# A change to a kernel

A Trainium2 kernel in raw Bass. Each change is traced through the code before it is run; then its result is given, and at the end why.

## The inputs

From the reference program:

~~~python
D_MODEL = 1024
BATCH = 1
SEQ = 512
DEPTH = 2
N_META = 16
S5_WIDTH = 512
S5_GROUP = 16
S5_GROUPS = S5_WIDTH // S5_GROUP
S5_STATE = 64
DT_MIN = 1e-3
DT_MAX = 1e-1
LRU_WIDTH = 512
LRU_HEADS = 8
LRU_HEAD_DIM = LRU_WIDTH // LRU_HEADS
CONV_WIDTH = 4
LRU_C = 8.0
N_BRANCH = 2
D_IN = S5_WIDTH + 2 * LRU_WIDTH + N_BRANCH * D_MODEL
DENSE_FF = 3 * D_MODEL
N_EXPERTS = 8
TOP_K = 2
EXPERT_FF = 3 * D_MODEL // 2
MOE_BLOCK = 256
N_DENSE = (DEPTH + 1) // 2
N_MOE = DEPTH // 2
EPS = 1e-6
kernel_name = "hybrid_s5_rglru_gated_moe_trunk"
~~~

The reference program's inputs, by name, type and shape:

~~~text
x: float32 [1, 512, 1024]
meta_tokens: float32 [16, 1024]
mix_norm: float32 [2, 1024]
w_in: float32 [2, 1024, 3584]
merge_bias: float32 [2, 2048]
s5_lambda_re: float32 [2, 32, 64]
s5_lambda_im: float32 [2, 32, 64]
s5_log_dt: float32 [2, 32]
s5_b_re: float32 [2, 32, 64, 16]
s5_b_im: float32 [2, 32, 64, 16]
s5_c_re: float32 [2, 32, 16, 64]
s5_c_im: float32 [2, 32, 16, 64]
s5_d: float32 [2, 512]
s5_w_glu: float32 [2, 512, 512]
s5_b_glu: float32 [2, 512]
s5_w_proj: float32 [2, 512, 1024]
lru_conv_w: float32 [2, 4, 512]
lru_conv_b: float32 [2, 512]
lru_w_rgate: float32 [2, 8, 64, 64]
lru_b_rgate: float32 [2, 512]
lru_w_igate: float32 [2, 8, 64, 64]
lru_b_igate: float32 [2, 512]
lru_lambda: float32 [2, 512]
lru_w_proj: float32 [2, 512, 1024]
w_out: float32 [2, 1024, 1024]
ffn_norm: float32 [2, 1024]
dense_w_gate: float32 [1, 1024, 3072]
dense_w_up: float32 [1, 1024, 3072]
dense_w_down: float32 [1, 3072, 1024]
router_w: float32 [1, 1024, 8]
router_b: float32 [1, 8]
moe_w_gate: float32 [1, 8, 1024, 1536]
moe_w_up: float32 [1, 8, 1024, 1536]
moe_w_down: float32 [1, 8, 1536, 1024]
final_norm: float32 [1024]
~~~

## The kernel

This version passes the check below. Parts that the changes do not touch are left out, as marked.

~~~python
from contextlib import ExitStack
import concourse.bass as bass
from concourse import mybir
F32 = mybir.dt.float32
F32R = mybir.dt.float32r
ALU = mybir.AluOpType
ACT = mybir.ActivationFunctionType
AX_X = mybir.AxisListType.X
P = 128
D = 1024
DK = D // P
META = 16
T = 512 + META
TH = T // 2
LAYERS = 2
W5 = 512
MT = W5 // P
GROUPS, GC, GS = 32, 16, 64
L = P // GC
NC = T // L
GB = 4
NB = GROUPS // GB
PADW = (2 * L - 1) * GC
TAPS = 400
SP2 = LAYERS * GROUPS
FF = 1536
FT = FF // P
EXPERTS = 8
TR = T - META
TOK = 128
TB = TR // TOK
AT0 = (0, META)
NT = (2, 2, 2, 1, 1, 1, 1, 1)
CAPS = tuple(n * TOK for n in NT)
BASE = tuple(sum(CAPS[:p]) for p in range(EXPERTS))
ORDER = (3, 0, 4, 1, 5, 2, 6, 7)
TILES = sum(NT)
BEFORE = tuple(sum(NT[r] for r in ORDER[:b]) for b in range(EXPERTS))
WIDE = sum(n == 2 for n in NT)
EXTRA = 4
SLOTS = (TILES + EXTRA) * TOK
ZROWS = 8
U32 = mybir.dt.uint32
EPS = 1e-6
LRU_C = 8.0
UNIT = 8 * P
RING = 3
HALVES = ((0, slice(0, UNIT // 2)), (1, slice(UNIT // 2, UNIT)))
U_IN = 28
U_GLU = 2
U_MIX = U_IN + U_GLU + 8 + 8
U_FF = 3 * FT
STEP = 6
UNITS = LAYERS * U_MIX + 2 * U_FF
U_MOE = 3 * FT
RAWS, WIDES = 9, 6
AHEAD = 4
HCOLS = 512
CH = FF // HCOLS
ACC_MIX, ACC_FF = 24, 16
# ... lines 61 to 65 left out
NCOL = _at
def build(nc, xT, W, cols_d, s5p, s5m, wg, rw, rb, fg, out, hs_d, u_d, y_d, xg_d, yg_d):
    ctx = ExitStack()
    with ctx:
        cursor = [16512]
        def region(nbytes):
            start = cursor[0]
            cursor[0] += (nbytes + 31) // 32 * 32
            return start
        def place(name, shape, dt=F32, at=None):
            n = 4
            for s in shape[1:]:
                n *= s
            if at is None:
                start = region(n)
            else:
                start = at[0]
                at[0] += (n + 31) // 32 * 32
                assert at[0] <= at[1], name
            return nc.alloc_sbuf_tensor_at(name, shape, dt, offset=start)
        def shared(nbytes):
            start = region(nbytes)
            return lambda: [start, start + nbytes]
        def sem(name):
            return ctx.enter_context(nc.semaphore(name))
        H = shared(4 * 2 * DK * T)
# ... lines 92 to 101 left out
        FFR = shared(4 * 2 * FT * T)
# ... lines 103 to 108 left out
        y2h = place("y2h", [P, MT, T], F32R, at=f)
        y2l = place("y2l", [P, MT, T], F32R, at=f)
        ybh = place("ybh", [P, MT, T], F32R, at=f)
        ybl = place("ybl", [P, MT, T], F32R, at=f)
        start = FFR()[0]
# ... lines 114 to 138 left out
        LR = shared(4 * (14 * T + T + 3 + 8))
# ... lines 140 to 156 left out
        UU = shared(4 * GROUPS * NC)
# ... lines 158 to 239 left out
        acc = ctx.enter_context(nc.psum_tensor("acc", [P, 2, 2, 512], F32))
        side = ctx.enter_context(nc.psum_tensor("side", [P, 4, 512], F32))
        def merge_sums(m):
            return (side[:, 0:2, :], side[:, 2:4, :]) if m % 2 else (acc[:, 0, :, :], acc[:, 1, :, :])
        side_free = [sem("side_free0"), sem("side_free1")]
        raw_landed = [[sem(f"raw_landed{i}_{h}") for h in range(2)] for i in range(RING)]
# ... lines 246 to 294 left out
        ZDMAS = SLOTS // P + EXTRA
        def col(name, layer, tile):
            at, n = COLS[name]
            return cols[:, at + layer * n + tile:at + layer * n + tile + 1]
        def use(u, more=0):
            return u % RING, u // RING + more
        def halves(x):
            return x.rearrange("p (b c) -> p b c", b=2)
        def live(l, x):
            return x[:, META:T] if l else halves(x)
        def summed(l, pair):
            return pair[:, 0, 0:TR] if l else pair[:, :, 0:TH]
        def perm(x):
            return x.rearrange("p j c -> p c j")
        def moe_sums(nt, t):
            return acc[:, t, :, :] if nt == 2 else acc[:, :, 1, :]
        def chunked(x):
            return x.rearrange("p (c j) -> p c j", j=L)
# ... lines 313 to 316 left out
        def moe_blocks():
            return [(b, BEFORE[b], NT[r], NT[ORDER[b + 1]] if b + 1 < EXPERTS else 0) for b, r in enumerate(ORDER)]
        def reach(eng, which, n):
            if not isinstance(n, int) or n > 0:
                eng.wait_ge(which, n)
        def hidden_at(tb, nt, c, t):
            return tb * 3 + (c * nt + t)
        hs_at_norm = [0, 8, 24, 32, 96]
        def slot_of(k):
            return divmod(k - 3, 3) if 3 <= k < 3 + 3 * NB else (None, None)
        KIND = [("u", m) for m in range(MT)]
# ... lines 328 to 350 left out
            def fetch(b, e, j):
                if j >= RAWS:
                    sp.wait_ge(wide_lo[(j - RAWS) % WIDES], b * (U_MOE // WIDES) + ((j - RAWS) // WIDES + 1))
                elif not isinstance(b, int) or b:
                    i = j + U_MOE - RAWS
                    sp.wait_ge(wide_lo[i % WIDES], b * (U_MOE // WIDES) + (i // WIDES + 1 - U_MOE // WIDES))
                sp.dma_start(mraw[j % RAWS][:, :], W[e * U_MOE + (UNITS + j), :, :]).then_inc(unit_landed[j % RAWS], 16)
# ... lines 358 to 373 left out
        def _(pool):
            g = nc.gpsimd
            chain = [0]
            def link(ins):
                chain[0] += 1
                ins.then_inc(pool_chain, 1)
                pool.wait_ge(pool_chain, chain[0])
            def tt(out, a, b, op):
                link(g.tensor_tensor(out, a, b, op))
# ... lines 383 to 397 left out
            def product(outr, outi, ar, ai, br, bi, x1=t1, x2=t2):
                tt(x1, ar, br, ALU.mult)
                tt(x2, ai, bi, ALU.mult)
                tt(x1, x1, x2, ALU.subtract)
                tt(x2, ar, bi, ALU.mult)
                tt(outi, ai, br, ALU.mult)
                tt(outi, outi, x2, ALU.add)
                link(g.tensor_copy(outr, x1))
# ... lines 406 to 418 left out
            for l in range(LAYERS):
# ... lines 420 to 437 left out
                for b in range(NB):
                    done = l * NB + b
                    gs = slice(l * GROUPS + b * GB, l * GROUPS + (b + 1) * GB)
                    v = lambda x: x.rearrange("p (g h) -> p g h", g=GB)
                    b1, braw, craw1, craw2 = (v(pbuf[:, b % 2, i, :]) for i in range(4))
# ... lines 443 to 513 left out
            def rows(d, at):
                return d[at:at + TOK, :] if isinstance(at, int) else d[bass.ds(at, TOK), :]
            def load(b, tb, nt, at):
                if b:
                    pool.wait_ge(xt_turned, tb)
                for t in range(nt):
                    pool.dma_start(xt[:, t, :], rows(xg_d, at + t * TOK)).then_inc(xt_landed[t], 16)
# ... lines 521 to 549 left out
        def _(act):
            a = nc.scalar
            chain = [0]
            def link(ins):
                chain[0] += 1
                ins.then_inc(act_chain, 1)
                act.wait_ge(act_chain, chain[0])
            def split_hi(u, more=0):
                if isinstance(u, int) and isinstance(more, int) and u + RING * more >= UNITS:
                    return
                s, n = use(u, more)
                if u >= RING:
                    act.wait_ge(unit_done[s], n)
                for h, cs in HALVES:
                    act.wait_ge(raw_landed[s][h], n * 16 + 16)
                    a.activation(wh[s][:, cs], raw[s][:, cs], ACT.Copy).then_inc(hi_ready[s], 1)
            def arrived(u, more=0):
                s, n = use(u, more)
                act.wait_ge(unit_done[s], n + 1)
            def square(i, m):
                if i == 0:
                    act.wait_ge(x_landed, 16 * DK)
                else:
                    act.wait_ge(hs_ready, hs_at_norm[i] - DK + m + 1)
                span = slice(META if i == 3 else 0, T)
                a.activation(hn[:, m, span], hs[:, m, span], ACT.Square).then_inc(sq_ready, 1)
            def norm(i):
                act.wait_ge(const_ready, 1)
                a.activation(warm[:, :], ones[:, 0:1], ACT.Sqrt)
                act.wait_ge(ss_ready, i + 1)
                a.activation(live(i == 3, rs[:, :]), summed(i == 3, side[:, 0:2, :]), ACT.Sqrt, scale=1.0 / D, bias=EPS)\
                    .then_inc(rms_ready, 1)
                if i == 3:
                    return
                for m in range(DK):
                    act.wait_ge(hn_ready, i * DK + m + 1)
                    a.activation(xh[:, m, :], hn[:, m, :], ACT.Copy).then_inc(xh_ready, 1)
# ... lines 587 to 601 left out
            def lru_out(l, q):
                for t in (2 * q, 2 * q + 1):
                    act.wait_ge(yb_ready, l * MT + t + 1)
                    a.activation(ybh[:, t, AT0[l]:T], gg[:, t, AT0[l]:T], ACT.Copy).then_inc(ybh_ready, 1)
            def gate_sigmoid(l, q):
                t, r = q // 2, q % 2
                act.wait_ge(gm_done, l * 8 + q + 1)
                act.wait_ge(u_out, 64 * (l + 1))
                dst = (ra, ii)[r]
                if t >= 2:
                    act.wait_ge(yb_ready, l * MT + 2)
                a.activation(halves(dst[:, t % 2, :]), side[:, 2:4, 0:TH], ACT.Sigmoid,
                             bias=col(("b_r", "b_i")[r], l, t)).then_inc(ri_ready, 1)
            def s5_back(l, t):
                for i in range(2):
                    act.wait_ge(y_out[i], 16 * L * (NB // 2 * l + t + 1))
                act.dma_start(yt[:, t, :, :].rearrange("p j c -> p (j c)"),
                              y_d[8 * t:8 * t + 8].rearrange("g h j c -> (g h) (j c)"))\
                   .then_inc(y_in[t == MT - 1], 16)
            def s5_out(l, tiles):
                act.wait_ge(y_in[tiles[0] == MT - 1], 16 * (l + 1) * len(tiles))
                cs = slice(AT0[l] // L, NC)
                for m in tiles:
                    a.activation(yt[:, m, :, cs], yt[:, m, :, cs], ACT.Gelu_apprx_tanh).then_inc(y1_ready, 1)
                for m in tiles:
                    act.wait_ge(y1_ready, l * MT + m + 1)
                    a.activation(chunked(y1h[:, m, AT0[l]:T]), perm(yt[:, m, :, cs]), ACT.Copy).then_inc(y1h_ready, 1)
            def mixer(l):
                u0, a0 = mix_u[l], mix_acc[l]
                for k in range(U_IN):
# ... lines 632 to 670 left out
                    if part == 0:
                        act.wait_ge(taps_done, n + 1)
                        a.activation(taps[:, :], side[:, 2, TAPS:TAPS + GB * GC], ACT.Copy).then_inc(taps_ready, 1)
                        act.wait_ge(p1_done, n + 1)
                        mt = side[:, 0, :].rearrange("p (g s) -> p g s", g=GB)
                        a.activation(m1[:, :, :], mt, ACT.Copy)
                        a.activation(m1y[:, :, 0:GS], mt[:, :, GS:P], ACT.Copy)
# ... lines 678 to 684 left out
                    elif part == 2:
# ... lines 686 to 688 left out
                        a.activation(ys[:, b % 2, :, :],
                                     side[:, 0, 0:GB * NC].rearrange("p (g c) -> p g c", g=GB),
                                     ACT.Copy).then_inc(ys_ready, 1)
                        act.wait_ge(ys_ready, n + 1)
# ... lines 693 to 728 left out
            def expert(l, u0, e, e_all):
                with act.Fori(0, 2 * FT // STEP) as it:
                    more = e * (U_FF // RING) + it * (STEP // RING)
                    for i in range(STEP // 2):
                        m = it * (STEP // 2) + i
                        u = u0 + 2 * i
                        split_hi(u + 2, more)
                        arrived(u, more)
                        a.activation(halves(gt[:, 0, :]), acc[:, 0, :, 0:TH], ACT.Silu).then_inc(acc_free[0], 1)
                        split_hi(u + 3, more)
                        act.wait_ge(f_ready, e_all * FT + m + 1)
                        a.activation(fh[:, m, :], ft[:, 0, :], ACT.Copy).then_inc(fh_ready, 1)
            def down(u0, e, last):
                more = e * (U_FF // RING)
                for j in range(FT):
                    split_hi(u0 + 2 * FT + j + 2, more)
                    if last and j and (j - 1) % 3:
                        square(2, down_tile(j - 1))
                if last:
                    act.dma_start(hs_d[:, 0:DK - 1, :], hs[:, 0:DK - 1, :]).then_inc(hs_saved, 16)
                    square(2, DK - 1)
            def silu_table():
                a.activation(warm[:, :], ones[:, 0:1], ACT.Silu)
# ... lines 752 to 770 left out
            for l in range(LAYERS):
# ... lines 772 to 782 left out
                expert(l, ff_u, e, e)
                down(ff_u, e, True)
            act.wait_ge(mg_ready, 2 * DK)
            for t in range(TB):
                act.wait_ge(tok_done, t + 1)
                a.activation(hs_tok[:, t, :].rearrange("p (b c) -> p b c", b=2),
                             side[0:TOK, 2 - t % 2 * 2:4 - t % 2 * 2, :], ACT.Copy).then_inc(hs_tok_ready, 1)
            act.wait_ge(lg_done, 1)
            a.activation(lgt[0:EXPERTS, :], acc[0:EXPERTS, 0, 0, 0:TR], ACT.Copy).then_inc(lgt_ready, 1)
            for t in range(TB):
# ... lines 793 to 796 left out
                a.activation(hn_tok[:, t, :].rearrange("p (b c) -> p b c", b=2),
                             side[0:TOK, 2 - t % 2 * 2:4 - t % 2 * 2, :], ACT.Copy).then_inc(hn_tok_ready, 1)
            def wide_hi_of(b, j):
                w, n = j % WIDES, b * (U_MOE // WIDES) + j // WIDES
                act.wait_ge(unit_landed[j % RAWS], (b * (U_MOE // RAWS) + (j // RAWS + 1)) * 16)
                reach(act, wide_done[w], n)
                a.activation(mwh[w][:, :], mraw[j % RAWS][:, :], ACT.Copy).then_inc(wide_hi[w], 1)
            def gather_hi(n, t):
                act.wait_ge(xt_turned, n + 1)
                a.activation(xth[:, t, :, :].rearrange("p (b k) s -> p b (k s)", b=2), side[:, 0:2, :], ACT.Copy)\
                    .then_inc(xth_ready, 1)
            def moe_block(b, tb, nt, nxt, slack=1):
                def arrived(j):
                    act.wait_ge(wide_done[j % WIDES], b * (U_MOE // WIDES) + (j // WIDES + 1))
                for j in range(U_MOE):
# ... lines 812 to 822 left out
                    if j in TURN_AT:
                        c = TURN_AT.index(j)
                        for t in range(nt):
                            n, x = hidden_at(tb, nt, c, t), (hidden_at(tb, nt, c, t) if slack else c) % 2
                            act.wait_ge(hidden_turned, n + 1)
                            a.activation(hth[:, t, 4 * c:4 * c + 4, :].rearrange("p k s -> p (k s)"), side[:, 2 + x, :],
                                         ACT.Copy).then_inc(hth_ready, 1)
                    if j in NEXT_AT and NEXT_AT.index(j) < nxt:
# ... lines 831 to 868 left out
        def _(dve):
            v = nc.vector
            chain = [0]
            def link(ins):
                chain[0] += 1
                ins.then_inc(dve_chain, 1)
                dve.wait_ge(dve_chain, chain[0])
            def tt(out, a, b, op):
                return v.tensor_tensor(out, a, b, op)
            def split_lo(u, more=0):
                if isinstance(u, int) and isinstance(more, int) and u + RING * more >= UNITS:
                    return
                s, n = use(u, more)
                for h, cs in HALVES:
                    dve.wait_ge(hi_ready[s], n * 2 + (h + 1))
                    tt(wl[s][:, cs], raw[s][:, cs], wh[s][:, cs].bitcast(F32), ALU.subtract).then_inc(lo_ready[s], 1)
            def arrived(u, more=0):
                s, n = use(u, more)
                dve.wait_ge(unit_done[s], n + 1)
            def norm(i):
                name, layer = (("mix_norm", 0), ("ffn_norm", 0), ("mix_norm", 1), ("ffn_norm", 1))[i]
                dve.wait_ge(rms_ready, i + 1)
                span = slice(META if i == 3 else 0, T)
                link(v.reciprocal(rs[:, span], rs[:, span]))
                def lower(m):
                    dve.wait_ge(xh_ready, xh_at_norm(i) + m + 1)
                    tt(xl[:, m, :], hn[:, m, :], xh[:, m, :].bitcast(F32), ALU.subtract).then_inc(xl_ready, 1)
# ... lines 896 to 916 left out
            def lru_pair(l, q):
                n = l * 2 + q
                dve.wait_ge(lru_a, 2 * n + 2)
                dve.wait_ge(xc_ready, l * MT + 2 * q + 2)
                pair = slice(2 * q, 2 * q + 2)
                link(tt(ii[:, :, :], ii[:, :, :], xc[:, pair, :], ALU.mult))
                link(tt(xc[:, pair, :], ra[:, :, :], ra[:, :, :], ALU.mult))
                v.scalar_tensor_tensor(out=th[:, :, :].rearrange("p a b -> p (a b)"),
                                       in0=xc[:, pair, :].rearrange("p a b -> p (a b)"), scalar=1.0,
                                       in1=th[:, :, :].rearrange("p a b -> p (a b)"),
                                       op0=ALU.add, op1=ALU.mult).then_inc(lru_m, 1)
            def lru_scan(l, q):
                n = l * 2 + q
                dve.wait_ge(lru_r, n + 1)
                pair = slice(2 * q, 2 * q + 2)
                link(tt(ii[:, :, :], ii[:, :, :], th[:, :, :], ALU.mult))
                v.tensor_tensor_scan(th[:, 0, :], ra[:, 0, :], ii[:, 0, :], 0.0, ALU.mult, ALU.add)
                link(v.tensor_tensor_scan(th[:, 1, :], ra[:, 1, :], ii[:, 1, :], 0.0, ALU.mult, ALU.add))
                k = 4 + 2 * (2 * q + 1) + 1
                dve.wait_ge(acc_free[1], mix_acc[l] + k // 2 + 1)
                for i in range(2):
                    tt(gg[:, 2 * q + i, AT0[l]:T], gg[:, 2 * q + i, AT0[l]:T], th[:, i, AT0[l]:T], ALU.mult)\
                        .then_inc(yb_ready, 1)
            def lru_out(l, q):
                for t in (2 * q, 2 * q + 1):
                    dve.wait_ge(ybh_ready, l * MT + t + 1)
                    ts = slice(AT0[l], T)
                    tt(ybl[:, t, ts], gg[:, t, ts], ybh[:, t, ts].bitcast(F32), ALU.subtract).then_inc(ybl_ready, 1)
            def mixer(l, setup=()):
                u0, a0 = mix_u[l], mix_acc[l]
                v.memset(cr[:, :, 0:1], 0.0)
                link(v.memset(sr[:, :, 0:1], 0.0))
                for k in range(U_IN):
# ... lines 950 to 956 left out
                    if part == 0:
                        dve.wait_ge(p1_done, n + 1)
                        for i in range(GB):
                            at = COLS["s5_d"][0] + l * GROUPS + b * GB + i
                            last = v.scalar_tensor_tensor(out=m3[:, i, :], in0=ident[:, 0:P], scalar=cols[:, at:at + 1],
                                                          in1=side[:, 1, i * P:(i + 1) * P], op0=ALU.mult, op1=ALU.add)
                        last.then_inc(m_dve, 1)
                        dve.wait_ge(c_ready, n + 1)
                        if n:
                            dve.wait_ge(p3_done, n)
                        gs = slice(l * GROUPS + b * GB, l * GROUPS + (b + 1) * GB)
                        w4 = [P, GB, L, GC]
                        ab = lambda x: x[:, 1:L + 1, gs].rearrange("p j g -> p g j").unsqueeze(3).to_broadcast(w4)
# ... lines 970 to 980 left out
                    elif part == 1:
                        dve.wait_ge(p2_done, n + 1)
                        dve.wait_ge(tab_ready, n + 1)
                        w3 = lambda bank: side[:, bank, 0:GB * NC].rearrange("p (g c) -> p g c", g=GB)
                        tt(rot[:, :, :], w3(2), cosT[:, :, :], ALU.mult)
                        link(tt(rot2[:, :, :], w3(3), sinT[:, :, :], ALU.mult))
# ... lines 987 to 995 left out
                    if kind == "x":
                        conv(l, m)
                ts, cs = slice(AT0[l], T), slice(AT0[l] // L, NC)
                for m in range(MT):
                    dve.wait_ge(y1h_ready, l * MT + m + 1)
# ... lines 1001 to 1003 left out
                for g in range(U_GLU):
# ... lines 1005 to 1012 left out
                    for i in range(2):
                        m = 2 * g + i
                        dve.wait_ge(y2h_ready, l * MT + m + 1)
                        tt(y2l[:, m, ts], ft[:, i, ts], y2h[:, m, ts].bitcast(F32), ALU.subtract).then_inc(y2l_ready, 1)
                for m in range(DK):
                    u = u0 + U_IN + U_GLU + m
# ... lines 1019 to 1044 left out
            def expert(l, u0, e, e_all):
                with dve.Fori(0, 2 * FT // STEP) as it:
                    more = e * (U_FF // RING) + it * (STEP // RING)
                    for i in range(STEP // 2):
                        m = it * (STEP // 2) + i
                        u = u0 + 2 * i
                        split_lo(u + 2, more)
                        split_lo(u + 3, more)
                        arrived(u + 1, more)
                        uses = e * ACC_FF + it * (STEP // 2) + (i + ff_acc + 1)
                        dve.wait_ge(acc_free[0], uses)
                        tt(halves(ft[:, 0, :]), halves(gt[:, 0, :]), acc[:, 1, :, 0:TH], ALU.mult).then_inc(acc_free[1], 1)
                        dve.wait_ge(acc_free[1], uses)
                        v.nop().then_inc(f_ready, 1)
                        dve.wait_ge(fh_ready, e_all * FT + m + 1)
                        tt(fl[:, m, :], ft[:, 0, :], fh[:, m, :].bitcast(F32), ALU.subtract).then_inc(fl_ready, 1)
                        dve.wait_ge(fl_ready, e_all * FT + m + 1)
            def down(l, u0, e, e_all, last):
                more = e * (U_FF // RING)
                for j in range(FT):
                    u = u0 + 2 * FT + j
                    if not (last and j >= FT - 2):
                        split_lo(u + 2, more)
                    if j % 3 == 0:
                        continue
                    m = 2 * (j // 3) + (j % 3 - 1)
                    arrived(u, more)
                    seen = hs_at_norm[2 * l + 1] + e * DK
                    if m == 0:
                        dve.wait_ge(hs_ready, seen)
                    v.tensor_tensor(halves(hs[:, m, :]), halves(hs[:, m, :]), acc[:, m % 2, :, 0:TH],
                                    ALU.add).then_inc(hs_ready, 1)
                    dve.wait_ge(hs_ready, seen + m + 1)
                    v.nop().then_inc(acc_free[m % 2], 1)
# ... lines 1079 to 1085 left out
            ROUND = 12582912.0
# ... lines 1087 to 1110 left out
                def link_square(outr, outi, ar, ai):
                    tt(t1, ar, ar, ALU.mult)
                    tt(t2, ai, ai, ALU.mult)
                    link(tt(t3, ar, ai, ALU.mult))
                    tt(outr, t1, t2, ALU.subtract)
                    link(tt(outi, t3, t3, ALU.add))
# ... lines 1117 to 1150 left out
            for l in range(LAYERS):
                if l:
                    norm(2)
                    mixer(1)
                    norm(3)
                    k = slice(0, TOK)
                    dve.wait_ge(lgt_done, 1)
                    dve.wait_ge(const_ready, 4)
# ... lines 1159 to 1239 left out
            def wide_lo_of(b, j):
                w = j % WIDES
                dve.wait_ge(wide_hi[w], b * (U_MOE // WIDES) + (j // WIDES + 1))
                tt(mwl[w][:, :], mraw[j % RAWS][:, :], mwh[w][:, :].bitcast(F32), ALU.subtract).then_inc(wide_lo[w], 1)
            def gather_lo(n, t):
                dve.wait_ge(xth_ready, n + 1)
                as2 = lambda x: x[:, t, :, :].rearrange("p (b k) s -> p b (k s)", b=2)
                tt(as2(xtl), side[:, 0:2, :], as2(xth).bitcast(F32), ALU.subtract).then_inc(xtl_ready, 1)
            def moe_block(b, tb, nt, nxt, slack=1):
                for j in range(U_MOE):
# ... lines 1250 to 1261 left out
                    if j in TURN_AT:
                        c = TURN_AT.index(j)
                        for t in range(nt):
                            n, x = hidden_at(tb, nt, c, t), (hidden_at(tb, nt, c, t) if slack else c) % 2
                            dve.wait_ge(hth_ready, n + 1)
                            flat = lambda y: y[:, t, 4 * c:4 * c + 4, :].rearrange("p k s -> p (k s)")
                            tt(flat(htl), side[:, 2 + x, :], flat(hth).bitcast(F32), ALU.subtract).then_inc(htl_ready, 1)
                    if j in NEXT_AT and NEXT_AT.index(j) < nxt:
                        t = NEXT_AT.index(j)
# ... lines 1271 to 1285 left out
            def normed(t):
                dve.wait_ge(rms2_ready, t + 1)
                link(v.reciprocal(ssq[k, t:t + 1], ssq[k, t:t + 1]))
                if t >= 2:
                    dve.wait_ge(out_done[t % 2], 16 * (t // 2))
                v.scalar_tensor_tensor(out=ot[:, t % 2, :], in0=hs_tok[:, t, :], scalar=ssq[k, t:t + 1],
                                       in1=gmb[:, :], op0=ALU.mult, op1=ALU.mult).then_inc(ot_ready, 1)
# ... lines 1293 to 1302 left out
        def _(pe):
            mm = nc.tensor.matmul
            def free(s, n):
                if not isinstance(n, int) or n > 0:
                    pe.wait_ge(acc_free[s], n)
            def unit(u, jobs, more=0, before=None, sums=None, short=False):
                spans = ((META, T),) if short else ((0, TH), (TH, T))
                s, n = use(u, more)
                pe.wait_ge(lo_ready[s], n * 2 + 2)
                for n, (k, a, hi, lo, first, last) in enumerate(jobs):
# ... lines 1313 to 1316 left out
                    for i, (w, x) in enumerate(parts):
                        for b, (t0, t1) in enumerate(spans):
                            out = acc[:, a, b, 0:t1 - t0] if sums is None else sums[a][:, b, 0:t1 - t0]
                            ins = mm(out, w, x[:, t0:t1],
                                     start=first and i == 0, stop=last and i == 2)
                ins.then_inc(unit_done[s], 1)
            def add_squares(i, m):
                pe.wait_ge(sq_ready, i * DK + m + 1)
                for b, (t0, t1) in enumerate(((META, T),) if i == 3 else ((0, TH), (TH, T))):
                    ins = mm(side[:, b, 0:t1 - t0], ones[:, :], hn[:, m, t0:t1],
                             start=m == 0, stop=m == DK - 1)
                if m == DK - 1:
                    ins.then_inc(ss_ready, 1)
            def norm(i):
                if i == 0:
                    pe.wait_ge(const_ready, 1)
                    for m in range(DK):
                        add_squares(i, m)
            def first_units(u, split):
                slots = [use(u + a) for a in range(2)]
                for s, n in slots:
                    pe.wait_ge(lo_ready[s], n * 2 + 2)
                for k in range(DK):
                    pe.wait_ge(xl_ready, split + k + 1)
                    for a, (s, _) in enumerate(slots):
                        w_hi, w_lo = (w[s][:, k * P:(k + 1) * P] for w in (wh, wl))
                        for i, (w, x) in enumerate(((w_hi, xh), (w_hi, xl), (w_lo, xh))):
                            for b in range(2):
                                ins = mm(acc[:, a, b, 0:TH], w, x[:, k, b * TH:(b + 1) * TH],
                                         start=k == 0 and i == 0, stop=k == DK - 1 and i == 2)
                        if k == DK - 1:
                            ins.then_inc(unit_done[s], 1)
            def gate_mm(l, q):
                t, r = q // 2, q % 2
                pe.wait_ge(xc_ready, l * MT + t + 1)
                pe.wait_ge(wg_landed, 32 * (l + 1))
                if l * 8 + q:
                    pe.wait_ge(ri_ready, l * 8 + q)
                pe.wait_ge(rot_ready, l * NB + q // 2 + 1)
                for hd in range(2):
                    rows = slice(hd * 64, hd * 64 + 64)
                    for b in range(2):
                        ins = mm(side[rows, 2 + b, 0:TH], gw[rows, r, t, :], xc[rows, t, b * TH:(b + 1) * TH],
                                 start=True, stop=True)
                ins.then_inc(gm_done, 1)
            def mixer(l):
                u0, a0 = mix_u[l], mix_acc[l]
                free(0, a0)
                free(1, a0)
                first_units(u0, xl_at_norm(2 * l))
                for k in range(2, U_IN):
                    free(k % 2, a0 + k // 2)
                    unit(u0 + k, [(j, k % 2, xh[:, j, :], xl[:, j, :], j == 0, j == DK - 1) for j in range(DK)],
                         short=l and KIND[k][0] in ("g", "gate"))
                    b, part = slot_of(k)
                    if b is None:
                        continue
                    n = l * NB + b
                    if part == 0:
                        pe.wait_ge(const_ready, 2)
                        pe.wait_ge(m1t_ready, n + 1)
                        pe.wait_ge(c_ready, n + 1)
                        if n:
                            pe.wait_ge(ys_ready, n)
                            pe.wait_ge(m_dve, n)
                        if b:
                            pe.wait_ge(ri_ready, l * 8 + min(2 * b - 1, 8))
                        for i in range(GB):
                            ins = mm(side[:, 2, TAPS + i * GC:TAPS + (i + 1) * GC], m1t[:, i, :], c1[:, i, :],
                                     start=True, stop=True)
                        ins.then_inc(taps_done, 1)
                        for i in range(GB):
                            nc.tensor.transpose(side[:, 0, i * P:(i + 1) * P], m1t[:, i, :], ident[:, 0:P])
                        pe.wait_ge(taps_ready, n + 1)
                        for j in range(L):
                            at = (L - 1 - j) * GC
                            out4 = side[:, 1, :].rearrange("p (g j h) -> p g j h", g=GB, h=GC)[:, :, j, :]
                            ins = mm(out4, ident[:, at:at + P], taps[:, :].rearrange("p (g h) -> p g h", g=GB),
                                     start=True, stop=True)
                        ins.then_inc(p1_done, 1)
                        if 1 <= b <= MT:
                            gate_mm(l, 2 * b - 1)
                    elif part == 1:
                        pe.wait_ge(m_act, n + 1)
                        pe.wait_ge(m_dve, n + 1)
                        pe.wait_ge(u_in, 16 * L * (l + 1))
                        if b:
                            pe.wait_ge(ri_ready, l * 8 + min(2 * b, 8))
                        for i in range(GB):
                            c = slice(i * NC, (i + 1) * NC)
                            mm(side[:, 2, c], m1[:, i, :], uu[:, b * GB + i, :], start=True, stop=True)
                            ins = mm(side[:, 3, c], m1y[:, i, :], uu[:, b * GB + i, :], start=True, stop=True)
                        ins.then_inc(p2_done, 1)
                    else:
                        pe.wait_ge(rot_ready, n + 1)
                        pe.wait_ge(m2_ready, n + 1)
                        for i in range(GB):
                            c = slice(i * NC, (i + 1) * NC)
                            mm(side[:, 0, c], m3[:, i, :], uu[:, b * GB + i, :], start=True, stop=False)
                            mm(side[:, 0, c], m2[:, i, :], cr[:, i, :], start=False, stop=False)
                            ins = mm(side[:, 0, c], m2y[:, i, :], sr[:, i, :], start=False, stop=True)
                        ins.then_inc(p3_done, 1)
                        if b < MT:
                            gate_mm(l, 2 * b)
                a1 = a0 + U_IN // 2
                for g in range(U_GLU):
                    free(0, a1 + g)
                    free(1, a1 + g)
                    unit(u0 + U_IN + g, [(4 * i + k, i, y1h[:, k, :], y1l[:, k, :], k == 0, k == MT - 1)
                                         for k in range(MT) for i in range(2)],
                         before={2 * k: (y1l_ready, l * MT + k + 1) for k in range(MT)} if g == 0 else None, short=l)
                pe.wait_ge(ybl_ready, (l + 1) * MT)
                for m in range(DK):
                    for i in range(2):
                        if m % 2 == 0:
                            free(i, a0 + 16 + m // 2)
                        elif l or m > 1:
                            pe.wait_ge(side_free[i], l * DK // 2 + m // 2)
                    unit(u0 + U_IN + U_GLU + m,
                         [(MT + k, 1, ybh[:, k, :], ybl[:, k, :], k == 0, k == MT - 1) for k in range(MT)]
                         + [(k, 0, y2h[:, k, :], y2l[:, k, :], k == 0, k == MT - 1) for k in range(MT)],
                         before={MT + k: (y2l_ready, l * MT + k + 1) for k in range(MT)} if m == 0 else None,
                         sums=merge_sums(m), short=l)
                for m in range(DK):
                    free(m % 2, a0 + 20 + m // 2)
                    if m == 0:
                        pe.wait_ge(xl_ready, xl_mix_end(l) - 1)
                    unit(u0 + U_MIX - DK + m,
                         [(k, m % 2, xh[:, k, :], xl[:, k, :], k == 0, k == DK - 1) for k in range(DK)],
                         before={DK - 1: (xl_ready, xl_mix_end(l))} if m == 0 else None, short=l)
                    if m >= 2:
                        add_squares(2 * l + 1, m - 2)
                add_squares(2 * l + 1, DK - 2)
                add_squares(2 * l + 1, DK - 1)
            def expert(l, u0, e, e_all):
                if e == 0:
                    free(0, ff_acc)
                    free(1, ff_acc)
                    first_units(u0, xl_at_norm(2 * l + 1))
                    for i in range(2, STEP):
                        free(i % 2, i // 2 + ff_acc)
                        unit(u0 + i, [(k, i % 2, xh[:, k, :], xl[:, k, :], k == 0, k == DK - 1) for k in range(DK)])
                with pe.Fori(1 if e == 0 else 0, 2 * FT // STEP) as it:
                    more = e * (U_FF // RING) + it * (STEP // RING)
                    for i in range(STEP):
                        free(i % 2, e * ACC_FF + it * (STEP // 2) + (i // 2 + ff_acc))
                        unit(u0 + i, [(k, i % 2, xh[:, k, :], xl[:, k, :], k == 0, k == DK - 1) for k in range(DK)], more)
            def down(l, u0, e, e_all, last=False):
                more = e * (U_FF // RING)
                for q in range(FT // 3):
                    tiles = [(2 * q + i, k) for i in range(2) for k in range(FT)]
                    for j in range(3):
                        jobs = []
                        for p, (m, k) in enumerate(tiles[8 * j:8 * j + 8]):
                            jobs.append((p, m % 2, fh[:, k, :], fl[:, k, :], k == 0, k == FT - 1))
                        pe.wait_ge(fl_ready, e_all * FT + (8 if q == 0 and j == 0 else FT))
                        for m, k in tiles[8 * j:8 * j + 8]:
                            if k == 0:
                                free(m % 2, e * ACC_FF + (ff_acc + FT + q))
                        unit(u0 + 2 * FT + 3 * q + j, jobs, more)
                        n = 3 * q + j - 2
                        if last and n >= 0 and n % 3:
                            add_squares(2, down_tile(n))
                if last:
                    add_squares(2, DK - 2)
                    add_squares(2, DK - 1)
            norm(0)
            mixer(0)
            norm(1)
            for l in range(LAYERS):
                if l:
                    norm(2)
                    mixer(1)
                    norm(3)
                    def rows_of(src, t, pair):
                        for m in range(DK):
                            ins = nc.tensor.transpose(side[0:TOK, 2 * pair + m // 4, m % 4 * P:(m % 4 + 1) * P],
                                                      src[:, m, META + t * TOK:META + (t + 1) * TOK], ident[:, 0:P])
                        ins.then_inc(tok_done, 1)
                    for t in range(TB):
                        if t == 1:
                            pe.wait_ge(rms_ready, 4)
                        if t >= 2:
                            pe.wait_ge(hs_tok_ready, t - 1)
                        rows_of(hs, t, 1 - t % 2)
                    pe.wait_ge(prep_pool, 16 * 2)
                    for m in range(DK):
                        pe.wait_ge(hn_ready, 3 * DK + m + 1)
                        ins = mm(acc[0:EXPERTS, 0, 0, 0:TR], rws[:, m, :], hn[:, m, META:T], start=m == 0, stop=m == DK - 1)
                    ins.then_inc(lg_done, 1)
                    pe.wait_ge(lgt_ready, 1)
                    for t in range(TB):
                        ins = nc.tensor.transpose(acc[0:TOK, 1, 0, t * EXPERTS:(t + 1) * EXPERTS],
                                                  lgt[0:EXPERTS, t * TOK:(t + 1) * TOK], ident[0:EXPERTS, 0:EXPERTS])
                    ins.then_inc(lgt_done, 1)
                    for t in range(TB):
                        pe.wait_ge(*((hn_tok_ready, t - 1) if t >= 2 else (hs_tok_ready, TB - 1 + t)))
                        if t == 2:
                            pe.wait_ge(mask_ready, 1)
                            sel = mask[0:TOK, :, :].rearrange("p t e -> p (t e)")
                            mm(acc[0:TOK, 1, 0, 0:TB * EXPERTS], tris[0:TOK, :], sel, start=True, stop=True)
                            mm(acc[0:TOK, 1, 1, 0:TB * EXPERTS], ones[0:TOK, 0:TOK], sel, start=True, stop=True)\
                                .then_inc(pos_done, 1)
                        rows_of(hn, t, 1 - t % 2)
                    continue
                for e in range(2):
                    expert(l, ff_u, e, e)
                    down(l, ff_u, e, e, e == 1)
            def turn_rows(n, t, uses):
                pe.wait_ge(xt_landed[t], uses * 16)
                reach(pe, xtl_ready, n)
                for m in range(DK):
                    ins = nc.tensor.transpose(side[:, m // 4, m % 4 * P:(m % 4 + 1) * P], xt[:, t, m * P:(m + 1) * P],
                                              ident[:, 0:P])
                ins.then_inc(xt_turned, 1)
            def moe_block(b, tb, nt, nxt, prev, slack=1):
                def product(out, w, cols, hi, lo, first, last):
                    mm(out, hi, mwh[w][:, cols], start=first, stop=False)
                    mm(out, lo, mwh[w][:, cols], start=False, stop=False)
                    return mm(out, hi, mwl[w][:, cols], start=False, stop=last)
                for j in range(U_MOE):
                    w = j % WIDES
                    pe.wait_ge(wide_lo[w], b * (U_MOE // WIDES) + (j // WIDES + 1))
                    if j < 2 * 4 * CH:
                        c, up, i = j // 8, j // 4 % 2, j % 4
                        for t in range(nt):
                            if i == 0 and not up:
                                if c == 0:
                                    pe.wait_ge(xtl_ready, tb + (t + 1))
                                    reach(pe, ytok_ready, tb - 1 if t == 0 and prev == 2 else tb)
                                else:
                                    pe.wait_ge(silu_ready, hidden_at(tb, nt, c - 1, t) + 1)
                            if i == 0 and up:
                                if c == 0:
                                    reach(pe, ytok_ready, tb)
                                else:
                                    pe.wait_ge(hidden_ready, hidden_at(tb, nt, c - 1, t) + 1)
                            for kk in range(2):
                                k = 2 * i + kk
                                ins = product(acc[:, up, t, :], w, slice(kk * HCOLS, (kk + 1) * HCOLS),
                                              xth[:, t, k, :], xtl[:, t, k, :], k == 0, k == DK - 1)
                    else:
                        k = j - 8 * CH
                        if k % 4 == 0:
                            pe.wait_ge(htl_ready, hidden_at(tb, nt, k // 4, nt - 1) + 1)
                        for t in range(nt):
                            if k == 0 and nt == 2:
                                pe.wait_ge(*((silu_ready if t == 0 else hidden_ready), hidden_at(tb, nt, CH - 1, 1) + 1))
                            for h in range(2):
                                ins = product(moe_sums(nt, t)[:, h, :], w, slice(h * HCOLS, (h + 1) * HCOLS),
                                              hth[:, t, k, :], htl[:, t, k, :], k == 0, k == FT - 1)
                            if k == FT - 1 and t == 0 and nt == 2:
                                ins.then_inc(y_first, 1)
                    ins.then_inc(wide_done[w], 1)
                    if j in TURN_AT:
                        c = TURN_AT.index(j)
                        for t in range(nt):
                            n, x = hidden_at(tb, nt, c, t), (hidden_at(tb, nt, c, t) if slack else c) % 2
                            pe.wait_ge(hidden_ready, n + 1)
                            reach(pe, htl_ready, n - slack)
                            for q in range(4):
                                ins = nc.tensor.transpose(side[:, 2 + x, q * P:(q + 1) * P], hb[:, x, q * P:(q + 1) * P],
                                                          ident[:, 0:P])
                            ins.then_inc(hidden_turned, 1)
                    if j in NEXT_AT and NEXT_AT.index(j) < nxt:
                        t = NEXT_AT.index(j)
                        turn_rows(tb + nt + t, t, sum(NT[r] > t for r in ORDER[:b + 2]))
            pe.wait_ge(hn_tok_ready, TB)
            pe.wait_ge(hs_tok_ready, TB)
            turn_rows(0, 0, 1)
            pe.wait_ge(tab_ready2, 1)
            prev = 0
            for b, tb, nt, nxt in moe_blocks():
                moe_block(b, tb, nt, nxt, prev)
                prev = nt
            n_extra = pe.value_load(tab[0:1, 0:1], min_val=0, max_val=EXTRA)
            with pe.If(n_extra > 0):
                with pe.Fori(0, n_extra) as i:
                    turn_rows(i + TILES, 0, i + (EXPERTS + 1))
                    moe_block(i + EXPERTS, i + TILES, 1, 0, 1, slack=0)
SILU_AT = (3, 11, 19)
MUL_AT = (7, 15, 23)
TURN_AT = (9, 17, 26)
NEXT_AT = (28, 31)
LRU_WB = 64
def xh_at_norm(i):
    return DK * (0, 2, 3)[i]
def xl_at_norm(i):
    return xh_at_norm(i)
def xh_at_mix(l):
    return DK * (1, 4)[l]
def xl_mix_end(l):
    return xh_at_mix(l) + DK
def down_tile(j):
    return 2 * (j // 3) + (j % 3 - 1)
def layout(inputs):
    import numpy as np
    a = {k: np.asarray(v) for k, v in inputs.items()}
    arrays = {}
    x = np.concatenate([a["meta_tokens"], a["x"][0]], axis=0)
    tiles = lambda v: np.moveaxis(v.reshape(-1, P, *v.shape[1:]), 0, 1)
    arrays["xT"] = tiles(x.T)
    W = np.empty((UNITS + EXPERTS * U_MOE, P, UNIT), np.float32)
    at = [0]
    def put(w):
        n = w.shape[0] // 8
        W[at[0]:at[0] + n] = np.moveaxis(w.reshape(n, 8, P, P), 1, 2).reshape(n, P, UNIT)
        at[0] += n
    def cut(w):
        k, m = w.shape
        return w.reshape(k // P, P, m // P, P).transpose(2, 0, 1, 3)
    def ffn(gate, up, down):
        g, u = cut(gate), cut(up)
        put(np.stack([g, u], axis=1).reshape(-1, P, P))
        put(cut(down).reshape(-1, P, P))
    def by_rows(e, gate, up, down):
        n = UNITS + e * U_MOE
        pairs = [w.reshape(4, 2, P, CH, HCOLS).transpose(3, 0, 2, 1, 4) for w in (gate, up)]
        W[n:n + 8 * CH] = np.stack(pairs, axis=1).reshape(8 * CH, P, UNIT)
        W[n + 8 * CH:n + U_MOE] = down.reshape(FT, P, D)
    for l in range(LAYERS):
        w = cut(a["w_in"][l])
        order = list(range(MT))
        for m in range(MT):
            order += [MT + m, 2 * MT + m]
        order += list(range(3 * MT, U_IN))
        put(w[order].reshape(-1, P, P))
        put(cut(a["s5_w_glu"][l]).reshape(-1, P, P))
        put(np.stack([cut(a["s5_w_proj"][l]), cut(a["lru_w_proj"][l])], axis=1).reshape(-1, P, P))
        put(cut(a["w_out"][l]).reshape(-1, P, P))
        if l == 0:
            for h in range(2):
                c = slice(h * FF, (h + 1) * FF)
                ffn(a["dense_w_gate"][0][:, c], a["dense_w_up"][0][:, c], a["dense_w_down"][0][c])
        else:
            for e in range(EXPERTS):
                by_rows(e, a["moe_w_gate"][0, e], a["moe_w_up"][0, e], a["moe_w_down"][0, e])
    assert at[0] == UNITS
    arrays["W"] = W
    cols = np.empty((P, NCOL), np.float32)
    for name, key in (("mix_norm", "mix_norm"), ("ffn_norm", "ffn_norm"), ("merge_bias", "merge_bias"),
                      ("conv_w", "lru_conv_w"), ("conv_b", "lru_conv_b"), ("b_r", "lru_b_rgate"),
                      ("b_i", "lru_b_igate"), ("lam", "lru_lambda"), ("b_glu", "s5_b_glu")):
        c, n = COLS[name]
        cols[:, c:c + LAYERS * n] = a[key].reshape(-1, P).T
    c, n = COLS["s5_d"]
    cols[:, c:c + LAYERS * n] = np.tile(a["s5_d"].reshape(SP2, GC).T, (L, 1))
    arrays["cols"] = cols
    lam = [np.tile(a[k].reshape(SP2, GS).T, (2, 1)) for k in ("s5_lambda_re", "s5_lambda_im")]
    dt = np.broadcast_to(a["s5_log_dt"].reshape(1, SP2), (P, SP2))
    arrays["s5p"] = np.stack([*lam, dt], axis=1)
    br, bi = (a[k].transpose(0, 2, 1, 3) for k in ("s5_b_re", "s5_b_im"))
    cr, ci = (a[k].transpose(0, 3, 1, 2) for k in ("s5_c_re", "s5_c_im"))
    both = [np.concatenate(p, axis=1) for p in ((br, bi), (bi, br), (cr, ci), (ci, cr))]
    m = np.stack(both, axis=2).reshape(LAYERS, P, 4, NB, GB * GC)
    arrays["s5m"] = m.transpose(0, 3, 1, 2, 4)
    wr, wi = (a[k].reshape(LAYERS, MT, P, LRU_WB).transpose(0, 2, 1, 3) for k in ("lru_w_rgate", "lru_w_igate"))
    arrays["wg"] = np.stack([wr, wi], axis=2)
    arrays["rw"] = tiles(a["router_w"][0])
    arrays["rb"] = np.broadcast_to(a["router_b"], (P, EXPERTS))
    arrays["fg"] = np.broadcast_to(a["final_norm"], (TOK, D))
    return {"in_" + k: np.ascontiguousarray(v) for k, v in arrays.items()}
def kernel(**inputs):
    import numpy as np
    from concourse import bacc
    from concourse.bass_utils import run_bass_kernel_spmd
    arrays = layout(inputs)
    nc = bacc.Bacc("TRN2", target_bir_lowering=False, num_devices=1)
    args = [nc.dram_tensor(k, v.shape, F32, kind="ExternalInput").ap() for k, v in arrays.items()]
    out = nc.dram_tensor("out_0", (TR, D), F32, kind="ExternalOutput").ap()
    scratch = [nc.dram_tensor(n, s, F32).ap() for n, s in
               (("hs_d", (P, DK, T)), ("u_d", (GROUPS, GC, L, NC)), ("y_d", (GROUPS, GC, L, NC)),
                ("xg_d", (SLOTS, D)), ("yg_d", (SLOTS, D)))]
    build(nc, *args, out, *scratch)
    r = run_bass_kernel_spmd(nc, [arrays], core_ids=[0]).results[0]["out_0"]
    return np.ascontiguousarray(r[None])
~~~

## The check

Each version is built for the chip and then run in the instruction-level simulator with its race detector on. The run must end, and the outputs must be finite and agree with the reference within bounds. A version can fail by a data race, a semaphore race, a deadlock, NaN or inf, wrong values, a read of memory that it has not written, or a refusal by the build. The simulator fills memory that was never written with NaN and refuses most reads of bytes that still belong to an earlier tile. The race detector takes semaphore waits and drains, with what follows from them, as order. Queue order serves between TensorE's matmuls and transposes, except in the row-tile case below; on another engine it does not order a compute instruction's write after an earlier compute instruction's read, whatever the distance. It also counts as data races, when nothing orders them, two engines on one PSUM bank and 32-partition quadrant, reads included; two matmuls from different row tiles of one tiling mode into one bank and quadrant; and two Pool instructions in which different Q7 cores both read or both write the same 16 partitions, the cores being counted from each operand's start partition. A wait on an engine's compute instruction covers its earlier compute instructions. Most reads of SBUF or PSUM bytes last written under another tensor's name are refused, padding included.

## Change 1, to the kernel above

~~~diff
--- before.py
+++ after.py
@@ -1522,6 +1522,13 @@
                 for e in range(2):
                     expert(l, ff_u, e, e)
                     down(l, ff_u, e, e, e == 1)
+            def keep_warm():
+                idle = side[:, 2:4, :]
+                a, b = y2l, ybh
+                f, g = a[:, :, :].bitcast(F32), b[:, :, :].bitcast(F32)
+                for n in (352, 176):
+                    for i in range(8):
+                        mm(idle[:, i % 2, 0:n], a[:, i % 4, 0:P], b[:, i % 4, 0:n], start=True, stop=True)
             def turn_rows(n, t, uses):
                 pe.wait_ge(xt_landed[t], uses * 16)
                 reach(pe, xtl_ready, n)
@@ -1583,6 +1590,7 @@
                         turn_rows(tb + nt + t, t, sum(NT[r] > t for r in ORDER[:b + 2]))
             pe.wait_ge(hn_tok_ready, TB)
             pe.wait_ge(hs_tok_ready, TB)
+            keep_warm()
             turn_rows(0, 0, 1)
             pe.wait_ge(tab_ready2, 1)
             prev = 0
~~~

### Trace

1. The diff, hunk by hunk.
- Hunk 1 defines `keep_warm`: 16 matmuls on TensorE into `idle = side[:, 2:4, :]` (PSUM banks 2 and 3 of `side`), stationary `y2l[:, i % 4, 0:P]`, moving `ybh[:, i % 4, 0:n]`, n = 352 then 176. `f, g` are views that no instruction uses. No semaphore is touched.
- Hunk 2 calls it after `pe.wait_ge(hs_tok_ready, TB)` and before `turn_rows(0, 0, 1)`.

2. Operands. i = 0: out `side[:, 2, 0:352]`, lhsT `y2l[:, 0, 0:128]`, rhs `ybh[:, 0, 0:352]`. i = 5: bank 3, tile 1. Last trip, n = 176, i = 7: `side[:, 3, 0:176]`, tile 3. K = 128, M = 128, and 352 ≤ 512 fp32 fits one bank. Tile indices stay below MT = 4, columns below T = 528. Both inputs are F32R in SBUF, both widths are even, and the output is contiguous fp32 in PSUM from partition 0. `start=True, stop=True` means nothing accumulates.

3. Earlier users of banks 2 and 3. `rows_of(hn, t, 1 - t % 2)` writes `side[0:TOK, 2 * pair + m // 4, ...]`; t = 0 and t = 2 give pair 1, banks 2 and 3. ScalarE reads `side[0:TOK, 2 - t % 2 * 2:4 - t % 2 * 2, :]` and increments `hn_tok_ready`; the `hs_tok` copies do likewise with `hs_tok_ready`. TB = 512 / 128 = 4. Can a copy still be reading? The waits for both semaphores at 4 stand directly above the call and cover all eight copies.

4. Later users of those banks. `turn_rows` writes banks 0 and 1. At j = 9 the transposes write `side[:, 2 + x, q * P:(q + 1) * P]` for q = 0..3, all 512 columns. The Trainium skill, "PSUM — Partial Sum Buffer", states that matmuls start and complete in program order; all of these use the full 128 rows, so no row tiles differ. ScalarE reads after `hidden_turned`, VectorE after `hth_ready`, so both follow the new writes, and they see transposed data only.

5. Who wrote the bytes read as `ybh`? `lru_out`: `a.activation(ybh[:, t, AT0[l]:T], ...)` with AT0 = (0, 16). Layer 0 writes columns 0:528; layer 1 writes only 16:528. `y2l` is written at `y2l[:, m, ts]` with `ts = slice(AT0[l], T)`, the same spans. The new matmuls read from column 0. Are columns 0:16 still held under these names after layer 1?

6. Placement. The four tensors `y2h`, `y2l`, `ybh`, `ybl` are placed `at=f`, printed between `FFR = shared(4 * 2 * FT * T)` and `start = FFR()[0]`. The binding of `f` and the placement of `fh`, `fl`, `y1h`, `y1l` are in lines left out. The printed sizes: FFR = 4·2·12·528 = 50688 bytes. One [P, MT, T] tensor is 4·4·528 = 8448 bytes; `y1h`, `y1l` and these four total 6 · 8448 = 50688. `fh[:, m, :]` and `fl[:, m, :]` for m < FT = 12 total 2 · 25344 = 50688. Both sets match the one region exactly, and each call of the lambda from `shared` restarts at the same `start`. The sizes point to an overlay of the y tensors on `fh` and `fl`.

7. Order of writes on that region. Layer 0 mixer writes the y tensors whole. The dense `expert` then writes `fh[:, m, :]` and `fl[:, m, :]` for every m = 0..11 and all 528 columns, which covers all 50688 bytes. Layer 1 mixer rewrites only columns 16:528 of `y2l` and `ybh`. Columns 0:16 of each tile were therefore last written under `fh` or `fl`. The layer 1 readers avoid them: `unit(..., short=l)` uses `spans = ((META, T),)`.

8. First new instruction. It reads `y2l[:, 0, 0:128]` and `ybh[:, 0, 0:352]`, columns 0:16 included. By step 7 those bytes belong to another tensor's name, and the check refuses such a read, whatever becomes of the product. This holds on every schedule.

9. A race on the same bytes? `start = FFR()[0]` shows further tensors placed over this region, in lines left out. If their writers run near the call, nothing in `keep_warm` waits on them, so a race or a further stale read is possible; the printed lines do not decide it. The printed writes to `y2l` and `ybh` precede the waits on `y2l_ready` and `ybl_ready` that TensorE passed in `mixer(1)`.

10. Semaphores and space. No increment or wait is added or removed, so counts are unchanged and no cycle forms. No allocation grows.

11. Weighing. The PSUM side closes by steps 3 and 4, and the operands are legal. The read of columns 0:16 of `y2l` and `ybh` is met at the first matmul of `keep_warm` and is schedule independent, given the overlay that the byte totals of step 6 indicate. The race of step 9 is only possible and ranks below. The forecast is a refused read of bytes last written under another tensor's name.

Verdict before the run: it reads memory that it has not written, or goes out of bounds (chance of passing: 7 in 100).

### Result

The version read memory that it had not written, or went out of bounds.

~~~text
RuntimeError: Attempt to read data for sbuf tensor y2l_68 (id: 25) accessed memory that's potentially conflicting with
  - pt1_92 (line 85, 
~~~

## Trying a fix

Step 8 found the refused read, of y2l_68. The cut message names pt1_92, likely one of step 9's further tensors, so avoiding columns 0:16 alone may not suffice. The operands must be written and still live: ident qualifies, because turn_rows reads it next; ybh needs the same replacement.

~~~diff
--- before.py
+++ after.py
@@ -1525,9 +1525,6 @@
             def keep_warm():
                 idle = side[:, 2:4, :]
-                a, b = y2l, ybh
-                f, g = a[:, :, :].bitcast(F32), b[:, :, :].bitcast(F32)
-                for n in (352, 176):
-                    for i in range(8):
-                        mm(idle[:, i % 2, 0:n], a[:, i % 4, 0:P], b[:, i % 4, 0:n], start=True, stop=True)
+                for i in range(33):
+                    mm(idle[:, i % 2, 0:P], ident[:, 0:P], ident[:, 0:P], start=True, stop=True)
             def turn_rows(n, t, uses):
                 pe.wait_ge(xt_landed[t], uses * 16)
~~~

Columns 0:P of ident feed transposes just before and after the call, so they are written and live. The 33 products of width 128 stream the original 4224 columns, into banks whose earlier readers are already waited for. No semaphore or allocation changes. The remaining risk is a left-out user of banks 2 and 3, or a build rule on one tensor serving as both operands; both look small. Chance of passing: 91 in 100.

The patched version passed the check.

The run confirms that matmuls on `ident[:, 0:P]` into the same banks pass; the patched version was not run on a chip. It cures the fault and gives up the `y2l` and `ybh` data and the widths 352 and 176. That `pt1` is one of step 9's tensors is a guess at left-out lines. Keeping both reads inside 16:528, which layer 1 rewrote, would suffice only if no other tensor was written over those columns afterwards. The printed lines do not settle that.

## Why change 1 failed

The check's rule decides: most reads of bytes last written under another tensor's name are refused, and this one is. Before the change, `short=l` protected the layer 1 readers. By the printed code only the checker objects: with `start=True, stop=True` nothing accumulates, and the transposes at j = 9 overwrite all 512 columns of a bank before `hth` and `htl` read them. Not run on a chip.

The trace in hindsight. Steps 5 and 8 foretold the refused read, though the message does not say which columns conflicted. Steps 6, 7 and 9 rested on left-out placements. Step 7's "last written under `fh` or `fl`" is not borne out: the message names `pt1`, whose placement and writers are not printed, and it is cut off before it could name others. The refusal bears out step 8's claim of "another tensor's name" for some of the bytes read, but does not show that they lie in columns 0:16. The byte totals of step 6 recount correctly (50688). The patched version's pass does not test the race left open in step 9: it no longer reads `y2l` or `ybh` in `keep_warm`.

To carry over. When an instruction reads a tensor that shares an SBUF region with others, check for every byte it reads that the last write was made under that tensor's name. A narrowed span such as `AT0[l]:T` can leave the rest to another tensor, and a later write under another name can take any of it.
